# A change to a kernel

A Trainium2 kernel in Tile. Each change is traced through the code before it is run; then its result is given, and at the end why.

## The inputs

From the reference program:

~~~python
D_MODEL = 1024
BATCH = 1
SEQ = 1024
DEPTH = 2
N_MEM = 256
XA_HEADS = 4
XA_HEAD_DIM = D_MODEL // XA_HEADS
GM_CHUNK = 128
GM_INNER = D_MODEL
GM_GROUPS = 8
GM_GROUP_DIM = GM_INNER // GM_GROUPS
RW_HEAD_DIM = 64
RW_HEADS = D_MODEL // RW_HEAD_DIM
RW_DECAY_LORA = max(32, int(round(1.8 * D_MODEL ** 0.5 / 32)) * 32)
RW_AAA_LORA = max(32, int(round(1.8 * D_MODEL ** 0.5 / 32)) * 32)
RW_MV_LORA = max(32, int(round(1.3 * D_MODEL ** 0.5 / 32)) * 32)
RW_GATE_LORA = max(32, int(round(0.6 * D_MODEL ** 0.8 / 32)) * 32)
RW_GN_EPS = 64e-5
NORM_EPS = 1e-12
D_FF = -(-8 * D_MODEL // (3 * 256)) * 256
RMS_EPS = 1e-6
LN_EPS = 1e-5
kernel_name = "gmlp_rwkv7_interleaved_memxattn_sandwich"
_first_inputs = setup_inputs
_narrow_inputs = setup_inputs
~~~

The reference program's inputs, by name, type and shape:

~~~text
x: float32 [1, 1024, 1024]
mem: float32 [1, 256, 1024]
norm_gains: float32 [2, 6, 1024]
mem_norm_gains: float32 [2, 1024]
xa_wq: float32 [2, 1024, 1024]
xa_wkv: float32 [2, 1024, 2048]
xa_wo: float32 [2, 1024, 1024]
ffn_w_in: float32 [2, 1024, 5632]
ffn_w_out: float32 [2, 2816, 1024]
gm_w_in: float32 [1, 1024, 2048]
gm_b_in: float32 [1, 2048]
gm_ln_g: float32 [1, 1024]
gm_ln_b: float32 [1, 1024]
gm_w_s: float32 [1, 8, 128, 128]
gm_b_s: float32 [1, 8, 128]
gm_w_out: float32 [1, 1024, 1024]
rw_mix: float32 [1, 6, 1024]
rw_w_rkv: float32 [1, 3, 1024, 1024]
rw_w0: float32 [1, 1024]
rw_w1: float32 [1, 1024, 64]
rw_w2: float32 [1, 64, 1024]
rw_a0: float32 [1, 1024]
rw_a1: float32 [1, 1024, 64]
rw_a2: float32 [1, 64, 1024]
rw_g1: float32 [1, 1024, 160]
rw_g2: float32 [1, 160, 1024]
rw_k_k: float32 [1, 1024]
rw_k_a: float32 [1, 1024]
rw_r_k: float32 [1, 16, 64]
rw_ln_g: float32 [1, 1024]
rw_ln_b: float32 [1, 1024]
rw_w_o: float32 [1, 1024, 1024]
rw_v0: float32 [0, 1024]
rw_v1: float32 [0, 1024, 32]
rw_v2: float32 [0, 32, 1024]
~~~

## The kernel

This version passes the check below. Parts that the changes do not touch are left out, as marked.

~~~python
from contextlib import ExitStack
import concourse.bass as bass
import concourse.tile as tile
from concourse import mybir
from concourse.masks import make_identity
F32 = mybir.dt.float32
F32R = mybir.dt.float32r
BF16 = mybir.dt.bfloat16
AF = mybir.ActivationFunctionType
ALU = mybir.AluOpType
AX = mybir.AxisListType
PSUM = bass.MemoryType.PSUM
P = 128
S = 1024
D = 1024
KD = D // P
NT = S // P
D_FF = 2816
RMS_EPS = 1e-6
LN_EPS = 1e-5
class Trunk:
    def __init__(self, tc, ctx, I):
# ... lines 23 to 25 left out
        self.const = ep(tc.tile_pool(name="const", bufs=1))
        self.sm = ep(tc.tile_pool(name="sm", bufs=20))
        self.ps = ep(tc.tile_pool(name="ps", bufs=8, space=PSUM))
        self.A = ep(tc.tile_pool(name="A", bufs=32))
        self.ident = self.const.tile([P, P], F32, name="ident")
        make_identity(nc, self.ident)
        self.junk = self.const.tile([P, 512], BF16, name="junk")
        self.ndram = 0
        self.fp32_in = False
        self.tasks = [[], []]
        self.open_main(3, 5, 4)
    def open_main(self, wr, wp, t4, side="right"):
        self.main = ExitStack()
        ep = self.main.enter_context
        self.wr = ep(self.tc.tile_pool(name="wr", bufs=wr, reuse_waits="tile", side=side))
        self.wp = ep(self.tc.tile_pool(name="wp", bufs=wp, reuse_waits="tile", side=side))
        self.t4 = ep(self.tc.tile_pool(name="t4", bufs=t4, reuse_waits="tile", side=side))
        self.gb = ep(self.tc.tile_pool(name="gb", bufs=2, reuse_waits="tile", side=side))
    def close_main(self):
        self.main.close()
    def later(self, task, q=0):
        self.tasks[q].append(task)
    def tick(self, n=1):
        for _ in range(n):
            for q in self.tasks:
                if q:
                    try:
                        next(q[0])
                    except StopIteration:
                        q.pop(0)
    def drain(self, q=None):
        while any(self.tasks) if q is None else self.tasks[q]:
            self.tick()
    def x(self, half):
        while half not in self.xT:
            assert any(self.tasks)
            self.tick()
        return self.xT[half]
    def order(self, n, lead):
        return [(m, 0) for m in range(lead)] + [(m, 1) for m in range(lead)] + [(m, h) for m in range(lead, n) for h in range(2)]
    def a32(self):
        return self.A.tile([P, D], F32, name="a", tag="a")
    def a32r(self):
        return self.A.tile([P, D], F32R, name="a", tag="a")
    def bank(self):
        return self.ps.tile([P, 512], F32, name="ps", tag="ps")
    def small(self, n=1):
        return self.sm.tile([P, n], F32, name="sm", tag="sm")
    def tmp(self):
        return self.t4.tile([P, D], F32, name="t4", tag="t4")
    def dram(self, shape, dtype=F32):
        self.ndram += 1
        return self.tc.dram_tile(shape, dtype, name=f"scr{self.ndram}")
    def split(self, hi, lo, src):
        self.nc.scalar.copy(hi, src)
        self.nc.vector.tensor_sub(lo, src, hi)
    def wsplit(self, dma_pairs):
        nc = self.nc
        raw = self.wr.tile([P, D], F32, name="wr", tag="wr")
        for dst, src in dma_pairs(raw):
            nc.sync.dma_start(dst, src)
        hi = self.wp.tile([P, D], F32R, name="wh", tag="wh")
        lo = self.wp.tile([P, D], F32R, name="wl", tag="wl")
        self.split(hi, lo, raw)
        return hi, lo
    def wcols(self, w, c0):
        def f(raw):
            return [(raw.rearrange("p (k c) -> p k c", k=KD),
                     w[:, c0:c0 + P].rearrange("(k p) c -> p k c", p=P))]
        hi, lo = self.wsplit(f)
        return hi.rearrange("p (k c) -> p k c", k=KD), lo.rearrange("p (k c) -> p k c", k=KD)
    def wrows(self, w, r0, c0=0):
        return self.wsplit(lambda raw: [(raw, w[r0:r0 + P, c0:c0 + D])])
    def mm3(self, out, ah, al, bh, bl, start, stop):
        nc = self.nc
        nc.tensor.matmul(out, lhsT=ah, rhs=bh, start=start, stop=False)
        nc.tensor.matmul(out, lhsT=ah, rhs=bl, start=False, stop=False)
        nc.tensor.matmul(out, lhsT=al, rhs=bh, start=False, stop=stop)
    def wrows2(self, w, r0, c0):
        def f(raw):
            return [(raw.rearrange("p (k c) -> p k c", k=2),
                     w[r0:r0 + 2 * P, c0:c0 + 512].rearrange("(k p) c -> p k c", p=P))]
        hi, lo = self.wsplit(f)
        return hi.rearrange("p (k c) -> p k c", k=2), lo.rearrange("p (k c) -> p k c", k=2)
    def proj_cols(self, w, xT, n=512, rate=1):
        ps = self.bank()
        wh, wl = w
        xh, xl = xT
        for k in range(KD):
            self.mm3(ps[:, :n], wh[:, k, :], wl[:, k, :], xh[k], xl[k], k == 0, k == KD - 1)
            if k % 4 == 3:
                self.tick(rate)
        return ps
    def rows_pass(self, xT, half, w, c0, evac, rate=1):
        xh, xl = xT
        for c in range(2):
            banks = [self.bank() for _ in range(4)]
            for kk in range(KD // 2):
                wh, wl = self.wrows2(w, kk * 2 * P, c0 + c * 512)
                for k2 in range(2):
                    k = 2 * kk + k2
                    for t in range(4):
                        ts_ = slice(t * P, (t + 1) * P)
                        self.mm3(banks[t], xh[k][:, ts_], xl[k][:, ts_], wh[:, k2, :], wl[:, k2, :], k == 0, k == KD - 1)
                    self.tick(rate)
            for t in range(4):
                evac(c, half * 4 + t, banks[t])
    def chunks(self):
        out = []
        for _ in range(2):
            tl = [self.a32r() for _ in range(KD // 2)]
            out.append([tl[k // 2][:, (k % 2) * 512:(k % 2) * 512 + 512] for k in range(KD)])
        return out
# ... lines 139 to 154 left out
    def gain_bc(self, row, g=None):
        if g is None:
            g = self.gb.tile([P, D], F32, name="gb", tag="gb")
        self.nc.sync.dma_start(g, row.partition_broadcast(P))
        return g
    def sumsq(self, ss, src):
        for c in range(2):
            self.nc.scalar.activation(self.junk, src[:, c * 512:c * 512 + 512], AF.Square, accum_out=ss[:, c:c + 1])
    def sums(self, n):
        s = self.small(2 * n)
        return s, s.rearrange("p (c n) -> p c n", c=2)
    def rstd2(self, s, n, scale, eps):
        self.nc.vector.tensor_add(s[:, 0:n], s[:, 0:n], s[:, n:2 * n])
        return self.rstd(s[:, 0:n], scale, eps)
    def turn(self, half, xs):
# ... lines 170 to 174 left out
        else:
            out = self.chunks()
        for k in range(KD):
            ps = self.bank()
# ... lines 179 to 186 left out
    def start(self, x, g):
        self.xT = {}
        def task(half):
# ... lines 190 to 197 left out
            for i in range(4):
# ... lines 199 to 202 left out
                yield
            yield from self.turn(half, xs)
        for half in range(2):
            self.later(task(half))
    def closer(self, gpost_row, xin, xout, gpre_row):
        nc = self.nc
# ... lines 209 to 212 left out
        def close(tiles, hs, s):
            n = len(tiles)
            xr = []
            for t in tiles:
                xr.append(self.tmp())
                nc.sync.dma_start(xr[-1], xin[t * P:(t + 1) * P, :])
            yield
            r = self.rstd2(s, n, 1.0 / D, RMS_EPS)
            yield
            s, s3 = self.sums(n)
            for i, t in enumerate(tiles):
                nc.vector.scalar_tensor_tensor(out=xr[i], in0=hs[i], scalar=r[:, i:i + 1], in1=xr[i], op0=ALU.mult, op1=ALU.add)
                nc.sync.dma_start(xout[t * P:(t + 1) * P, :], xr[i])
                if gpre is not None:
                    self.sumsq(s3[:, :, i], xr[i])
                yield
            if gpre is None:
                return
            r = self.rstd2(s, n, 1.0 / D, RMS_EPS)
            yield
            for i in range(n):
                nc.vector.scalar_tensor_tensor(out=hs[i], in0=xr[i], scalar=r[:, i:i + 1], in1=gpre, op0=ALU.mult, op1=ALU.mult)
            yield
            self.fp32_in = fp32_in
            yield from self.turn(tiles[0] // 4, hs)
        close.gpost, close.follow = gpost, gpre is not None
        return close
    def out_half(self, x, half, w, close, rate=1):
        nc = self.nc
        hs = []
        s, s3 = self.sums(4)
        def evac(c, t, ps):
            i = t % 4
            if c == 0:
                hs.append(self.a32())
            cs = slice(c * 512, c * 512 + 512)
            nc.scalar.activation(self.junk, ps, AF.Square, accum_out=s3[:, c:c + 1, i])
            nc.vector.tensor_mul(hs[i][:, cs], ps, close.gpost[:, cs])
        self.rows_pass(x, half, w, 0, evac, rate)
        return close(range(half * 4, half * 4 + 4), hs, s)
    def out_rows(self, xT, w, close, rate=1):
        task = self.out_half(xT(0), 0, w, close, rate)
        x = xT(1)
        self.later(task)
        self.later(self.out_half(x, 1, w, close, rate))
    def ffn(self, w_in, w_out, mk_close):
        nc = self.nc
# ... lines 260 to 262 left out
        for gi, size in enumerate(sizes):
# ... lines 264 to 287 left out
            for t in range(NT):
# ... lines 289 to 291 left out
                for c in range(2):
# ... lines 293 to 300 left out
                    if last:
                        nc.scalar.activation(self.junk, y[t][:, cs], AF.Square, accum_out=s3[:, c:c + 1, t % n])
                        nc.vector.tensor_mul(y[t][:, cs], y[t][:, cs], close.gpost[:, cs])
                    self.tick()
                if last and t % n == n - 1:
                    self.later(close(range(t - n + 1, t + 1), y[t - n + 1:t + 1], s))
    def params(self, parts):
        nc = self.nc
# ... lines 309 to 316 left out
        out = self.const.tile([P, n], F32, name="pcol")
        nc.vector.tensor_copy(out, ps[:, :n])
        return out
    def gmlp(self, w_in, b_in, ln_b, w_s, b_s, w_out, bu, lng, between, mk_close):
        nc = self.nc
        E = {}
# ... lines 323 to 387 left out
        for half in range(2):
            vs = []
            def evac(c, t, ps):
                cs = slice(c * 512, c * 512 + 512)
                if c == 0:
                    vs.append(self.tmp())
                nc.vector.tensor_add(vs[t % 4][:, cs], ps, bv[:, cs])
            self.rows_pass(self.x(half), half, w_in, D, evac)
            if half == 0:
                between()
                self.later(setup())
            self.later(gate(half, vs))
        prod = [self.chunks(), self.chunks()]
        ws = []
        for m, half in self.order(KD, 4):
            if half == 0:
                ws.append(self.wcols(w_in, m * P))
            ps = self.proj_cols(ws[m], self.x(half))
            while half not in E:
                self.tick()
            nc.scalar.activation(ps, ps, AF.Gelu, bias=bu[:, m:m + 1])
            mixed = E["mixed"]
# ... lines 410 to 448 left out
    def mem_kv(self, mem, wkv):
# ... lines 450 to 453 left out
        for h in range(4):
            kt = self.A.tile([P, 2, 512], F32R, name="a", tag="a")
# ... lines 456 to 461 left out
        for k in range(KD):
            wh, wl = self.wrows(wkv, k * P, D)
            for mt in range(2):
                a = slice(mt * P, (mt + 1) * P)
                for c in range(2):
                    cs = slice(c * 512, c * 512 + 512)
                    self.mm3(banks[mt][c], mk(mh, k)[:, a], mk(ml, k)[:, a], wh[:, cs], wl[:, cs], k == 0, k == KD - 1)
            self.tick()
        for mt in range(2):
            vt = [self.A.tile([P, 4, 256], F32R, name="a", tag="a") for _ in range(2)]
# ... lines 472 to 476 left out
    def xattn(self, kv, wq, wo, mk_close):
        nc = self.nc
        q, ws = [], []
        for m, half in self.order(KD, 4):
# ... lines 481 to 484 left out
            nc.scalar.copy(q[m][:, half * 512:half * 512 + 512], ps)
        self.drain()
        oc = [[[], []], [[], []]]
        scale = 1.0 / 16.0
        def load(half, h):
            kvh, kvl = self.a32r(), self.a32r()
            nc.gpsimd.dma_start(kvh, kv[h, :, 0])
            nc.gpsimd.dma_start(kvl, kv[h, :, 1])
            qh, ql = self.a32r(), self.a32r()
            for dt in range(2):
                ds = slice(dt * 512, dt * 512 + 512)
                self.split(qh[:, ds], ql[:, ds], q[2 * h + dt][:, half * 512:half * 512 + 512])
            return {"kv": (kvh, kvl), "q": (qh, ql)}
# ... lines 498 to 518 left out
        def turn(T, tp):
            if tp == 0:
                T["pt"] = [self.a32r().rearrange("p (m t) -> p m t", m=2) for _ in range(2)]
            p = T["p"][:, tp * 512:tp * 512 + 512]
            pt = self.bank()
            for mc in range(2):
                for i in range(2):
                    nc.tensor.transpose(pt[:, mc * 256 + i * P:mc * 256 + (i + 1) * P],
                                        p[:, i * 256 + mc * P:i * 256 + (mc + 1) * P], self.ident)
            ds = slice(tp * 256, tp * 256 + 256)
            self.split(T["pt"][0][:, :, ds], T["pt"][1][:, :, ds], pt.rearrange("p (m t) -> p m t", m=2))
# ... lines 530 to 559 left out
        for _ in heads(0):
            pass
        self.later(heads(1))
        def xT(half):
            if half == 1:
                self.drain()
            return oc[half]
        self.out_rows(xT, wo, mk_close(), 2)
    def rwkv_consts(self, pool):
        nc = self.nc
        self.mask = pool.tile([P, 2, 1, 64], F32, name="mask")
        nc.gpsimd.memset(self.mask, 1.0)
        for r in (0, 64):
            for c, base in ((0, -1), (1, 0)):
                v = self.mask[r:r + 64, c, 0, :]
                nc.gpsimd.affine_select(out=v, in_=v, pattern=[[1, 64]], base=base, channel_multiplier=-1,
                                        compare_op=ALU.is_ge, fill=0.0)
        self.chunk_on = pool.tile([P, 512], BF16, name="chunk_on")
        nc.gpsimd.memset(self.chunk_on, 1.0)
        nc.gpsimd.memset(self.chunk_on.rearrange("p (c t) -> p c t", t=64)[:, :, 0:1], 0.0)
# ... lines 580 to 593 left out
    def shifted(self, out, half, i, C):
        xh, xl = [], []
        for kk in range(KD // 2):
            for x, y in zip((xh, xl), self.mixed(half, i, kk, C)):
                x += [y[:, :512], y[:, 512:]]
            yield
        out[half] = xh, xl
    def lora_in(self, w, c0, n, reps):
        m = reps * n
        def f(raw):
            v = raw[:, 0:KD * m].rearrange("p (k c) -> p k c", k=KD)
            return [(v[:, :, r * n:r * n + n], w[:, c0:c0 + n].rearrange("(k p) c -> p k c", p=P)) for r in range(reps)]
        nc = self.nc
        raw = self.wr.tile([P, D], F32, name="wr", tag="wr")
        for dst, src in f(raw):
            nc.sync.dma_start(dst, src)
        hi = self.wp.tile([P, D], F32R, name="wh", tag="wh")
        lo = self.wp.tile([P, D], F32R, name="wl", tag="wl")
        self.split(hi[:, :KD * m], lo[:, :KD * m], raw[:, :KD * m])
        return [x[:, :KD * m].rearrange("p (k c) -> p k c", k=KD) for x in (hi, lo)]
    def lora_stack(self, w, r0, n):
        nc = self.nc
        raw = self.wr.tile([P, D], F32, name="wr", tag="wr")
        for r in range(2):
            nc.sync.dma_start(raw[r * n:r * n + n, :], w[r0:r0 + n, :])
        st = self.a32r()
        nc.scalar.copy(st[0:2 * n, :], raw[0:2 * n, :])
        nc.vector.tensor_sub(st[n:2 * n, :], raw[n:2 * n, :], st[n:2 * n, :])
        return st
# ... lines 623 to 646 left out
    def rwkv_keys(self, W, C, d, half, x):
# ... lines 648 to 650 left out
        for m in range(KD):
# ... lines 652 to 658 left out
            nc.sync.dma_start(d["k"][m, :, sl], kt[:, :512])
        self.later(self.rwkv_norms(ssb, d["rn"][:, sl]))
    def rwkv_norms(self, ssb, rn):
        nc = self.nc
# ... lines 663 to 678 left out
    def rwkv_cols(self, w, d, half, x, rate=1):
        nc = self.nc
        for m in range(KD):
            rt = self.tmp()[:, :512]
            ps = self.proj_cols(self.wcols(w, m * P), x, rate=rate)
            nc.scalar.copy(rt, ps)
            nc.sync.dma_start(d[m, :, half * 512:half * 512 + 512], rt)
    def rwkv_rows(self, w, d, half, x):
        nc = self.nc
        vs = []
        def evac(c, t, ps):
            if c == 0:
                vs.append(self.tmp())
            v = vs[t % 4]
            nc.scalar.copy(v[:, c * 512:c * 512 + 512], ps)
            if c == 1:
                nc.sync.dma_start(d[t * P:(t + 1) * P, :], v)
        self.rows_pass(x, half, w, 0, evac)
    def rwkv_project(self, W, C, filler, before_last, D_):
# ... lines 698 to 702 left out
        self.sel = self.const.tile([P, 2], F32, name="sel")
# ... lines 704 to 706 left out
        def lora(i, w1, w2, func, out):
            w = self.lora_in(W[w1], 0, 64, 2)
            th, tl = self.a32r(), self.a32r()
            for half in range(2):
                yield from self.lora_mid(half, i, C, [(w, 64, 2, func, th, tl)])
            st = self.lora_stack(W[w2], 0, 64)
            for m in range(KD):
# ... lines 714 to 721 left out
        def decay(m, sl, ps):
            o = self.tmp()[:, :512]
            nc.scalar.activation(o, ps, AF.Sigmoid, bias=C["w0"][:, m:m + 1])
            nc.sync.dma_start(d["sig"][m, :, sl], o)
# ... lines 726 to 739 left out
        G = {}
        def gate():
            wA = self.lora_in(W["g1"], 0, P, 1)
            wB = self.lora_in(W["g1"], P, 32, 2)
            gt = G["t"] = [self.a32r() for _ in range(4)]
            for half in range(2):
                yield from self.lora_mid(half, 5, C, [(wA, P, 1, AF.Sigmoid, gt[0], gt[1]), (wB, 32, 2, AF.Sigmoid, gt[2], gt[3])])
        xs = [{}, {}, {}]
        units = [(j, half) for j in range(3) for half in range(2)]
        mixes = (1, 2, 0)
        others = {0: lora(3, "w1", "w2", AF.Tanh, decay), 2: lora(4, "a1", "a2", None, rate), 3: gate()}
        def first():
            while 0 not in self.xT:
                yield
            yield from self.shifted(xs[0], 0, 1, C)
        self.later(first(), 1)
        filler()
        for u, (j, half) in enumerate(units):
            if u + 1 < len(units):
                j2, h2 = units[u + 1]
                self.later(self.shifted(xs[j2], h2, mixes[j2], C))
            if u in others:
                self.later(others[u], 1)
            while half not in xs[j]:
                self.tick()
            x = xs[j].pop(half)
            if u == 5:
                self.drain()
                self.hF = None
                before_last()
# ... lines 770 to 775 left out
        def gate_out():
# ... lines 777 to 779 left out
            for m in range(KD):
# ... lines 781 to 789 left out
                nc.sync.dma_start(d["g"][m], o)
                self.tick(2)
        return d, gate_out
    def rwkv_prep(self, R, B, pi, p, half, d, C):
        nc = self.nc
        T = B["T"][pi] = {}
        sl = slice(half * 512, half * 512 + 512)
        ck = lambda x: x.rearrange("p (c t) -> p c t", t=64)
        tt = lambda: R["tt"].tile([P, 512], F32, name="tt", tag="tt")
        ld = {}
        for n in ("sig", "kkn", "b", "km", "r"):
            ld[n] = R["ld"].tile([P, 512], F32, name="ld", tag="ld")
# ... lines 802 to 816 left out
        T["D"] = R["D"].tile([P, 9], F32, name="D", tag="D")
# ... lines 818 to 820 left out
        AR = T["AR"] = self.A.tile([P, 8, 2, 64], F32, name="ar", tag="a")
        trans = lambda shape: R["bk"].tile(shape, F32, name="bk", tag="bk") if "bk" in R else self.A.tile(shape, F32, name="bk", tag="a")
        BK = trans([P, 8, 2, 64])
# ... lines 824 to 833 left out
        T["bo"] = R["D"].tile([P, 8], F32, name="bo", tag="bo")
        nc.scalar.copy(T["bo"], pb[:, 0:8])
        GA = trans([P, 2, 8, 64])
        T["GR"] = self.A.tile([P, 2, 8, 64], F32, name="gr", tag="a")
        T["BT"] = self.A.tile([P, 8, P], F32, name="bt", tag="a")
# ... lines 839 to 859 left out
        UV = T["UV"] = self.A.tile([P, 8, 2, 64], F32, name="uv", tag="a")
# ... lines 861 to 867 left out
                    nc.tensor.matmul(ps[0:64, o:o + 64], lhsT=GA[64:128, h, q * 4 + c, :], rhs=UV[64:128, q * 4 + c, h, :], start=True, stop=True)
            nc.scalar.copy(UV[0:64, q * 4:q * 4 + 4].rearrange("i c h v -> i c (h v)"), ps[0:64].rearrange("i (c n) -> i c n", c=4))
            yield
    def rwkv_batch(self):
        return {"T": [None] * 4,
                "D1": self.dram([2, 4, 2, 8, 32, 32]),
                "D2": self.dram([2, 4, 2, 8, 32, 32]),
                "D3": self.dram([4, 32, 2, 8, 32]), "D4": self.dram([4, 32, 2, 8, 32])}
    def rwkv_solve(self, R, B):
        nc = self.nc
        fl = lambda x: x.rearrange("b p h c i t -> (b p h c) (i t)")
        A = R["inv"].tile([P, 32, 32], F32, name="invA", tag="invA")
        nc.sync.dma_start(A.rearrange("p i t -> p (i t)"), fl(B["D1"]))
        Z = R["inv"].tile([P, 32, 32], F32, name="invZ", tag="invZ")
        nc.gpsimd.memset(Z, 0.0)
        nc.gpsimd.memset(Z.rearrange("p i t -> p (i t)")[:, 0:1024:33], 1.0)
        yield
        pend = None
        for i in range(31):
            for t in range(i + 1, min(i + 3, 32)):
                nc.vector.scalar_tensor_tensor(out=Z[:, 0:i + 1, t], in0=Z[:, 0:i + 1, i], scalar=A[:, i, t:t + 1], in1=Z[:, 0:i + 1, t],
                                               op0=ALU.mult, op1=ALU.add)
            if pend:
                nc.vector.tensor_add(pend[0], pend[0], pend[1])
                pend = None
            n = 29 - i
            if n > 0:
                pr = R["inv"].tile([P, 256], F32, name="invP", tag="invP", bufs=3)[:, 0:(i + 1) * n].rearrange("p (j t) -> p j t", j=i + 1)
                nc.gpsimd.tensor_mul(pr, Z[:, 0:i + 1, i:i + 1].broadcast_to([P, i + 1, n]),
                                     A[:, i:i + 1, i + 3:32].broadcast_to([P, i + 1, n]))
                pend = Z[:, 0:i + 1, i + 3:32], pr
            yield
        X = R["inv"].tile([64, 32, 32], F32, name="invX", tag="invA")
        nc.gpsimd.tensor_copy(X, Z[0:64].rearrange("p j t -> p t j"))
        nc.sync.dma_start(fl(B["D2"]), Z.rearrange("p i t -> p (i t)"))
        for p in range(4):
            nc.sync.dma_start(B["D3"][p].rearrange("i h c t -> (h c) i t"), X[p * 16:p * 16 + 16])
        yield
    def rwkv_merge(self, R, B):
        nc = self.nc
        Ts = B["T"]
        x1 = R["inv"].tile([P, 2, 2, 8, 32], F32, name="x1", tag="invA")
        for i, n in enumerate(("D3", "D4")):
            nc.sync.dma_start(x1[:, i].rearrange("i h c t -> i (h c t)"), B[n].rearrange("p i h c t -> (p i) (h c t)"))
        for pi, T in enumerate(Ts):
            T["Z"] = R["Z"][pi // 2][64 * (pi % 2):64 * (pi % 2) + 64]
            for bl in range(2):
                s = slice(bl * 32, bl * 32 + 32)
                nc.sync.dma_start(T["Z"].rearrange("p h c t -> p (h c) t")[s, :, s], B["D2"][bl, pi].rearrange("h c i t -> i (h c) t"))
        yield
        tt = R["inv"].tile([P, 2, 512], F32, name="x1t", tag="invZ")
        tt = [tt[:, i] for i in range(2)]
        for pi, T in enumerate(Ts):
            r0 = 64 * (pi % 2)
            hi = slice(r0 + 32, r0 + 64)
            p1 = self.bank()
            ps = slice(pi * 32, pi * 32 + 32)
            for h in range(2):
                for c in range(8):
                    o = (h * 8 + c) * 32
                    nc.tensor.matmul(p1[hi, o:o + 32], lhsT=x1[ps, 1, h, c, :], rhs=x1[ps, 0, h, c, :], start=True, stop=True,
                                     tile_position=(pi * 32, r0 + 32))
            nc.scalar.copy(tt[pi // 2][hi, :], p1[hi, :])
            yield
        for pi, T in enumerate(Ts):
            r0 = 64 * (pi % 2)
            lo, hi = slice(r0, r0 + 32), slice(r0 + 32, r0 + 64)
            zt = R["Z"][pi // 2]
            p2 = self.bank()
            for h in range(2):
                for c in range(8):
                    o = (h * 8 + c) * 32
                    nc.tensor.matmul(p2[lo, o:o + 32], lhsT=tt[pi // 2][hi, o:o + 32], rhs=zt[hi, h, c, 32:64], start=True, stop=True,
                                     tile_position=(r0 + 32, r0))
            nc.scalar.copy(zt[lo, :, :, 32:64], p2[lo, :].rearrange("p (h c t) -> p h c t", h=2, c=8))
            yield
    def rwkv_chunks(self, R, B, ps_, half, states):
        nc = self.nc
        Ts = B["T"]
        for pi, p in enumerate(ps_):
            if half == 0:
                states[p] = [R["st"].tile([P, P], F32, name="s", tag=f"s{p}", bufs=2) for _ in range(2)]
                for x in states[p]:
                    nc.gpsimd.memset(x, 0.0)
            else:
                s0, s1 = states[p]
                nc.scalar.activation(s1, s0, AF.Copy, scale=Ts[pi]["D"][:, 8:9])
                states[p] = [s1, s0]
        for c in range(8):
            for pi, p in enumerate(ps_):
                T = Ts[pi]
                AR, UV, Z, BT, GR = T["AR"], T["UV"], T["Z"], T["BT"], T["GR"]
                zr = slice(64 * (pi % 2), 64 * (pi % 2) + 64)
                bk = self.bank()
                rhs, u, sp = bk[zr, 0:128], bk[0:64, 128:256], bk[:, 256:320]
                s0, s1 = states[p]
                first, last = half == 0 and c == 0, half == 1 and c == 7
                rs = R["st"].tile([P, P], F32, name="rs", tag="rs", bufs=4)
                uvc = UV[0:64, c].rearrange("i h v -> i (h v)")
                if first:
                    nc.scalar.copy(rs[zr, :], uvc)
                else:
                    nc.tensor.matmul(rhs, lhsT=AR[:, c, 0, :], rhs=s0, start=True, stop=True)
                    nc.vector.tensor_add(rs[zr, :], rhs, uvc)
                for h in range(2):
                    ho = slice(h * 64, h * 64 + 64)
                    nc.tensor.matmul(u[:, ho], lhsT=Z[:, h, c, :], rhs=rs[zr, ho], start=True, stop=True)
                nc.scalar.copy(uvc, u)
                if not last:
                    for h in range(2):
                        hs = slice(h * 64, h * 64 + 64)
                        nc.tensor.matmul(sp[hs, :], lhsT=BT[:, c, hs], rhs=UV[:, c, h, :], start=True, stop=True)
                to = slice((c % 2) * 64, (c % 2) * 64 + 64)
                yo = bk[to, 320:448]
                if not first:
                    nc.tensor.matmul(yo, lhsT=AR[:, c, 1, :], rhs=s0, start=True, stop=False)
                for h in range(2):
                    nc.tensor.matmul(yo[:, h * 64:h * 64 + 64], lhsT=GR[:, h, c, :], rhs=UV[:, c, h, :], start=first, stop=first or h == 1)
                if not last:
                    dc = T["D"][:, c:c + 1]
                    if first:
                        for h in range(2):
                            hs = slice(h * 64, h * 64 + 64)
                            nc.vector.tensor_scalar_mul(s1[hs, hs], sp[hs, :], dc[hs, :])
                    else:
                        ds = R["st"].tile([P, P], F32, name="ds", tag="ds", bufs=3)
                        nc.scalar.activation(ds, s0, AF.Copy, scale=dc)
                        for h in range(2):
                            hs = slice(h * 64, h * 64 + 64)
                            nc.vector.scalar_tensor_tensor(out=s1[hs, hs], in0=sp[hs, :], scalar=dc[hs, :], in1=ds[hs, hs], op0=ALU.mult, op1=ALU.add)
                nc.scalar.copy(AR[to, c - c % 2].rearrange("i a v -> i (a v)"), yo)
                states[p] = [s1, s0]
                yield
    def rwkv_post(self, R, B, pi, p, half, d, C):
        nc = self.nc
        T = B["T"][pi]
        sl = slice(half * 512, half * 512 + 512)
        last = half == 1 and p >= 4
        ld = lambda n: self.a32()[:, :512] if last else R["po"].tile([P, 512], F32, name=n, tag="po")
        eng = nc.vector if last else nc.gpsimd
        vt, yc = ld("vt"), ld("yc")
        nc.sync.dma_start(vt.rearrange("p (t c) -> p t c", t=4), d["v"][sl, p * P:(p + 1) * P].rearrange("(t p) c -> p t c", p=P))
        yv = T["AR"].rearrange("p (j q) a t -> p j q (a t)", q=2)[:, :, 0, :].rearrange("p j (h v) -> p j h v", h=2)
        mu = self.small(8)
        nc.vector.tensor_reduce(mu.rearrange("p (j h) -> p j h", h=2), yv, axis=AX.X, op=ALU.add)
        nc.vector.tensor_scalar_mul(mu, mu, 1.0 / 64)
        y4 = lambda x: x.rearrange("p (j h v) -> p j h v", j=4, h=2)
        bc = lambda x: x.rearrange("p (j h o) -> p j h o", h=2, o=1).broadcast_to([P, 4, 2, 64])
        eng.tensor_tensor(out=y4(yc), in0=yv, in1=bc(mu), op=ALU.subtract)
        nc.gpsimd.tensor_mul(y4(vt), y4(vt), bc(T["bo"]))
        B["T"][pi] = None
        sq = self.bank()
        nc.scalar.activation(sq, yc, AF.Square)
        yield
        yield
        ss = self.small(8)
        nc.vector.tensor_reduce(ss, sq.rearrange("p (c v) -> p c v", c=8), axis=AX.X, op=ALU.add)
        r = self.rstd(ss, 1.0 / 64, 64e-5)
        nc.gpsimd.tensor_mul(y4(yc), y4(yc), bc(r))
        g = ld("g")
        nc.sync.dma_start(g, d["g"][p, :, sl])
        yield
        yield
        ps = self.bank()
        for t in range(4):
            nc.tensor.transpose(ps[:, t * P:(t + 1) * P], yc[:, t * P:(t + 1) * P], self.ident)
        z = yc
        nc.scalar.activation(z, ps, AF.Identity, scale=C["ln_g"][:, p:p + 1], bias=C["ln_b"][:, p:p + 1])
        pv = self.bank()
        for t in range(4):
            nc.tensor.transpose(pv[:, t * P:(t + 1) * P], vt[:, t * P:(t + 1) * P], self.ident)
        nc.vector.tensor_add(z, z, pv)
        eng.tensor_mul(z, z, g)
        nc.sync.dma_start(d["z"][p, :, sl], z)
        yield
    def rwkv(self, W, C, filler, mk_close):
        nc = self.nc
        batches = [(ps_, half) for half in range(2) for ps_ in ((0, 1, 2, 3), (4, 5, 6, 7))]
        B = [self.rwkv_batch() for _ in batches]
        R, states = {}, {}
        left, top, right = ExitStack(), ExitStack(), ExitStack()
        def pools(stack, side, *nb):
            for n, bufs in nb:
                R[n] = stack.enter_context(self.tc.tile_pool(name="r" + n, bufs=bufs, reuse_waits="tile", side=side))
        def stagger(gens, lag):
            gens = list(gens)
            done = [False] * len(gens)
            n = 0
            while not all(done):
                for i, g in enumerate(gens):
                    if n >= i * lag and not done[i]:
                        try:
                            next(g)
                        except StopIteration:
                            done[i] = True
                n += 1
                yield
        def prep(b):
            return stagger([self.rwkv_prep(R, B[b], pi, p, batches[b][1], D_[0], C) for pi, p in enumerate(batches[b][0])], 6)
        def chunks(b):
            yield from self.rwkv_merge(R, B[b])
            yield from self.rwkv_chunks(R, B[b], *batches[b], states)
        def post(b):
            return stagger([self.rwkv_post(R, B[b], pi, p, batches[b][1], D_[0], C) for pi, p in enumerate(batches[b][0])], 1 if b == 3 else 5)
        def run(*gens, rate=1):
            for g in gens:
                for _ in g:
                    self.tick(rate)
        def gated(half):
            xh, xl = self.chunks()
            for k in range(KD):
                t = R["ld"].tile([P, 512], F32, name="zt", tag="ld")
                nc.sync.dma_start(t, D_[0]["z"][k, :, half * 512:half * 512 + 512])
                self.split(xh[k], xl[k], t)
            return xh, xl
        D_ = []
        def before_last():
            self.close_main()
            pools(left, "left", ("inv", 1), ("D", 8))
            self.rwkv_consts(left.enter_context(self.tc.tile_pool(name="rconst", bufs=1, reuse_waits="tile", side="left")))
            pools(left, "left", ("ld", 7))
            pools(top, "left", ("tt", 4))
            self.open_main(2, 3, 2)
            self.later(prep(0))
        d, gate_out = self.rwkv_project(W, C, filler, before_last, D_)
        self.drain()
        self.later(self.rwkv_solve(R, B[0]))
        gate_out()
        self.close_main()
        pools(top, "left", ("bk", 4))
        pools(right, "right", ("z", 1), ("st", 1), ("po", 3))
        R["Z"] = [R["z"].tile([P, 2, 8, 64], F32, name=f"z{i}", tag=f"z{i}") for i in range(2)]
        for z in R["Z"]:
            nc.gpsimd.memset(z[32:64, :, :, 0:32], 0.0)
            nc.gpsimd.memset(z[96:128, :, :, 0:32], 0.0)
        p1 = prep(1)
        while any(self.tasks):
            next(p1)
            self.tick(2)
        self.later(p1)
        run(chunks(0))
        self.drain()
        self.later(self.rwkv_solve(R, B[1]))
        self.later(post(0), 1)
        run(prep(2))
        self.drain()
        self.later(self.rwkv_solve(R, B[2]))
        run(chunks(1))
        self.drain()
        self.later(post(1), 1)
        self.later(prep(3))
        run(chunks(2))
        self.drain()
        top.close()
        self.open_main(2, 2, 1, "left")
        self.later(self.rwkv_solve(R, B[3]))
        self.later(post(2), 1)
        gain, tmp = self.gain_bc, self.tmp
        self.gain_bc = lambda row: gain(row, self.a32())
        self.tmp = self.a32
        close = mk_close()
        x = gated(0)
        first = self.out_half(x, 0, W["o"], close, 2)
        self.drain()
        self.later(first, 1)
        run(chunks(3))
        self.drain()
        run(post(3))
        x = gated(1)
        self.gain_bc, self.tmp = gain, tmp
        self.close_main()
        right.close()
        left.close()
        self.open_main(3, 5, 4)
        self.later(self.out_half(x, 1, W["o"], close))
    def rwkv_params(self, cols):
        nc = self.nc
        C = {"mix": cols[:, 0:48]}
        for i, n in enumerate(("w0", "a0", "k_k", "k_a", "r_k", "ln_g", "ln_b")):
            C[n] = cols[:, 48 + 8 * i:56 + 8 * i]
        C["omm"] = self.const.tile([P, 48], F32, name="omm")
        nc.vector.tensor_scalar(C["omm"], C["mix"], -1.0, 1.0, op0=ALU.mult, op1=ALU.add)
        C["omka"] = self.const.tile([P, KD], F32, name="omka")
        nc.vector.tensor_scalar(C["omka"], C["k_a"], -1.0, 1.0, op0=ALU.mult, op1=ALU.add)
        return C
def trunk(tc, ctx, I, out):
    T = Trunk(tc, ctx, I)
    ng = I["norm_gains"]
    rows = lambda a: a.rearrange("(m p) -> m p", p=P)
    cols = T.params([rows(I["gm_b_in"][0][:D]), rows(I["gm_ln_g"][0]), I["rw_mix"][0].rearrange("i (m p) -> (i m) p", p=P)]
                    + [rows(I["rw_" + n][0]) for n in ("w0", "a0", "k_k", "k_a")]
                    + [rows(I["rw_r_k"][0].rearrange("h n -> (h n)"))]
                    + [rows(I["rw_" + n][0]) for n in ("ln_g", "ln_b")])
    C = T.rwkv_params(cols[:, 16:])
    W = {"rkv": I["rw_w_rkv"][0], "o": I["rw_w_o"][0]}
    for n in ("w1", "w2", "a1", "a2", "g1", "g2"):
        W[n] = I["rw_" + n][0]
    xs = [I["x"][0]] + [T.dram([S, D]) for _ in range(5)] + [out[0]]
    gains = [ng[i, j] for i in range(2) for j in range(6)] + [None]
    def mk(n):
        def f():
            T.fp32_in = n == 2
            if n == 2:
                mem_in(1)
            return T.closer(gains[2 * n + 1], xs[n], xs[n + 1], gains[2 * n + 2])
        return f
    T.start(xs[0], T.gain_bc(gains[0]))
    kvs = []
    mem = {}
    def mem_in(i):
        mem[i] = []
        T.later(T.mem_in(I["mem"][0], I["mem_norm_gains"][i], mem[i]), i)
    def mem_kv(i):
        while not mem[i]:
            T.tick()
        kvs.append(T.mem_kv(mem[i], I["xa_wkv"][i]))
    for i in range(2):
        if i == 0:
            mem_in(0)
            T.gmlp(I["gm_w_in"][0], I["gm_b_in"][0], I["gm_ln_b"][0], I["gm_w_s"][0], I["gm_b_s"][0], I["gm_w_out"][0],
                   cols[:, 0:8], cols[:, 8:16], lambda: mem_kv(0), mk(0))
        else:
            T.rwkv(W, C, lambda: mem_kv(1), mk(3))
        T.xattn(kvs[i], I["xa_wq"][i], I["xa_wo"][i], mk(3 * i + 1))
        T.ffn(I["ffn_w_in"][i], I["ffn_w_out"][i], mk(3 * i + 2))
    T.drain()
    T.close_main()
_INS = ["x", "mem", "norm_gains", "mem_norm_gains", "xa_wq", "xa_wkv", "xa_wo", "ffn_w_in", "ffn_w_out",
        "gm_w_in", "gm_b_in", "gm_ln_g", "gm_ln_b", "gm_w_s", "gm_b_s", "gm_w_out",
        "rw_mix", "rw_w_rkv", "rw_w0", "rw_w1", "rw_w2", "rw_a0", "rw_a1", "rw_a2", "rw_g1", "rw_g2",
        "rw_k_k", "rw_k_a", "rw_r_k", "rw_ln_g", "rw_ln_b", "rw_w_o"]
def kernel(**inputs):
    import numpy as np
    import concourse.bacc as bacc
    from concourse.bass_utils import run_bass_kernel_spmd
    nc = bacc.Bacc("TRN2", target_bir_lowering=False, num_devices=1)
    arrays, I = {}, {}
    for name in _INS:
        a = np.ascontiguousarray(inputs[name])
        arrays[f"in_{name}"] = a
        I[name] = nc.dram_tensor(f"in_{name}", a.shape, mybir.dt.from_np(a.dtype), kind="ExternalInput").ap()
    out = nc.dram_tensor("out", (1, S, D), F32, kind="ExternalOutput").ap()
    with tile.TileContext(nc, schedule_with_timeline_sim=True) as tc, ExitStack() as ctx:
        trunk(tc, ctx, I, out)
    r = run_bass_kernel_spmd(nc, [arrays], core_ids=[0])
    return r.results[0]["out"]
~~~

## The check

Each version is built for the chip and then run in the instruction-level simulator with its race detector on. The run must end, and the outputs must be finite and agree with the reference within bounds. A version can fail by a data race, a semaphore race, a deadlock, NaN or inf, wrong values, a read of memory that it has not written, or a refusal by the build. The simulator fills memory that was never written with NaN and refuses most reads of bytes that still belong to an earlier tile. Tile gives a tile its slot at its first write; tiles of one tag take their slots in the order in which the code first writes them, while other ready work may be reordered; a deadlock over slots is found when the kernel is built.

## Change 1, to the kernel above

~~~diff
--- before.py
+++ after.py
@@ -1065,7 +1065,6 @@
         def prep(b):
             return stagger([self.rwkv_prep(R, B[b], pi, p, batches[b][1], D_[0], C) for pi, p in enumerate(batches[b][0])], 6)
         def chunks(b):
-            yield from self.rwkv_merge(R, B[b])
             yield from self.rwkv_chunks(R, B[b], *batches[b], states)
         def post(b):
             return stagger([self.rwkv_post(R, B[b], pi, p, batches[b][1], D_[0], C) for pi, p in enumerate(batches[b][0])], 1 if b == 3 else 5)
@@ -1100,27 +1099,24 @@
         for z in R["Z"]:
             nc.gpsimd.memset(z[32:64, :, :, 0:32], 0.0)
             nc.gpsimd.memset(z[96:128, :, :, 0:32], 0.0)
-        p1 = prep(1)
-        while any(self.tasks):
-            next(p1)
-            self.tick(2)
-        self.later(p1)
+        self.drain()
+        self.later(prep(1))
+        run(self.rwkv_merge(R, B[0]))
         run(chunks(0))
         self.drain()
-        self.later(self.rwkv_solve(R, B[1]))
+        run(self.rwkv_solve(R, B[1]))
         self.later(post(0), 1)
         run(prep(2))
         self.drain()
-        self.later(self.rwkv_solve(R, B[2]))
-        run(chunks(1))
-        self.drain()
+        run(self.rwkv_merge(R, B[1]), self.rwkv_solve(R, B[2]), chunks(1))
+        run(self.rwkv_merge(R, B[2]))
         self.later(post(1), 1)
         self.later(prep(3))
         run(chunks(2))
         self.drain()
         top.close()
         self.open_main(2, 2, 1, "left")
-        self.later(self.rwkv_solve(R, B[3]))
+        run(self.rwkv_solve(R, B[3]))
         self.later(post(2), 1)
         gain, tmp = self.gain_bc, self.tmp
         self.gain_bc = lambda row: gain(row, self.a32())
@@ -1130,7 +1126,7 @@
         first = self.out_half(x, 0, W["o"], close, 2)
         self.drain()
         self.later(first, 1)
-        run(chunks(3))
+        run(self.rwkv_merge(R, B[3]), chunks(3))
         self.drain()
         run(post(3))
         x = gated(1)
~~~

### Trace

1. The diff, hunk by hunk.
   - `chunks(b)` loses `yield from self.rwkv_merge(R, B[b])`. It touches x1 (tag invA), x1t (tag invZ), R["Z"], PSUM banks and T["Z"].
   - The `p1 = prep(1)` loop becomes `self.drain()`, `self.later(prep(1))`, `run(self.rwkv_merge(R, B[0]))`. It moves prep(1) (tags a, bk, ld, tt, D, bo) and the tail of solve 0 relative to each other.
   - Solve 1 changes from a queued task to `run(...)` before post(0) and prep(2).
   - Batch 1 becomes `run(merge 1, solve 2, chunks(1))`, then `run(merge 2)`. The drain between chunks(1) and the queueing of post(1) goes.
   - Solve 3 becomes `run(...)` after `open_main(2, 2, 1, "left")`.
   - `run(chunks(3))` becomes `run(merge 3, chunks(3))`.
   - No shape, pool size, operand, engine or matmul flag changes.

2. Is every batch merged exactly once before its chunks? `rwkv_chunks` reads `T["Z"]`, a key set only in `rwkv_merge`. Merge 0 precedes chunks(0). Merge 1 is the first generator in the list that ends with chunks(1), and `for g in gens` exhausts each in turn. Merge 2 precedes chunks(2), and merge 3 heads the list with chunks(3). All four are covered, so there is no missing key.

3. Generators are made early but their bodies run late. `Ts = B["T"]` is taken at the first `next`, and the list is the same object throughout. Each merge needs T to be a dict. Prep(0) was queued in `before_last` and drained after `rwkv_project`. Prep(1) is drained after chunks(0). Prep(2) is run directly. Prep(3) is drained after chunks(2). `B["T"][pi] = None` occurs only in post, which always follows that batch's chunks.

4. Does the solve precede its merge in traced order? Solve 0 is queued before `gate_out()`, and the new `self.drain()` ends it before merge 0. Solve 1 is run whole after prep(1) drained, two statements before merge 1. Solve 2 sits after merge 1 and before chunks(1), so it ends before `run(self.rwkv_merge(R, B[2]))`; its D1 comes from prep(2), already run and drained. Solve 3 is run after prep(3) drained, and merge 3 comes later. D2 and D3 are therefore written, in traced order, before `nc.sync.dma_start(x1[:, i]...` and the `T["Z"]` loads. The lines that write D1 and D4 are in the left-out part of `rwkv_prep`; all of prep precedes each use either way.

5. Tags invA and invZ have one slot each. The new sequence on invA is A0, X0, x1(0), A1, X1, x1(1), A2, X2, x1(2), A3, X3, x1(3). On invZ it is Z0, x1t(0), Z1, x1t(1), Z2, x1t(2), Z3, x1t(3). Can a cycle arise inside one solve? X takes A's slot, and X's copy reads only `Z[0:64]`. A's last reader is the update at i = 30: `range(31, min(33, 32))` gives t = 31 only, on vector, before X is traced. The gpsimd product reading A stops at i = 28, where n = 1. A is released without X, so X gets its slot.

6. Inside merge: x1 waits for X, whose last readers are four D3 DMAs. x1t waits for Z, whose last readers are the copy into X and the D2 DMA. Neither waits on anything in merge. Solve 2 then waits for x1(1), last read by the p1 matmuls at pi = 3, and x1t(1), last read by the p2 matmuls at pi = 3. Those matmuls are all traced before solve 2. The formerly interleaved order of x1(1), A2, Z2, x1t(1) becomes strictly sequential, so the wait graph only loses crossings.

7. R["Z"] is a single pair of tiles shared by every batch. Could merge 2 overwrite values that chunks(1) still needs? Merge 2 is traced after chunks(1) has been exhausted, through `for _ in g`, so its DMA writes follow the reads `lhsT=Z[:, h, c, :]` in program order and Tile records that dependency. Merge 1 likewise follows all of chunks(0), and merge 3 all of chunks(2). The lower-left zero blocks come from the memsets on rows 32:64 and 96:128. Merge DMAs write only the (0:32, 0:32) and (32:64, 32:64) blocks of each 64-row half, while `nc.scalar.copy(zt[lo, :, :, 32:64]` writes the upper-right. The zeros survive and no byte is unwritten.

8. Slots of tag a: 32. A prep keeps AR, GR, BT, UV for four pairs, 16 slots. During chunks(0), batches 0 and 1 hold 32. BK and GA of prep(1) use `R["bk"]`, opened before the first `next` of prep(1). Starting prep(1) later cannot raise this count. Merge and solve take none from A. Prep(2) begins after chunks(0), whose UV, BT and GR of batch 0 free 12 slots; the four AR slots follow post(0), whose `vt` and `yc` use tag po since `last` is false. Does post(0) in turn need anything from prep(2)? Its printed reads are AR, bo, constants and DRAM, so no cycle closes through them. The same count holds for prep(3) with post(1).

9. Tags D and bo have 8 slots each, 4 per batch. Prep(2) reuses batch 0's. Batch 0's D is last read in chunks(0), and bo in post(0). Both are independent of prep(2). For prep(3) the owners are batch 1's, last read in chunks(1) and post(1).

10. PSUM: 8 banks in tag ps. The newly adjacent code is merge 0 with prep(1), through `self.tick(rate)`. p1 is filled, then copied to tt, before the yield; p2 likewise. No printed bank in merge stays open across a yield. The PSUM page of the Trainium skill says two engines may not touch one bank and quadrant at once; each merge matmul has its own bank tile, and the copy depends on it through that tile. In chunks, `bk` is unchanged and also ends before its yield.

11. The removed drain: at `run(self.rwkv_merge(R, B[1]), ...)` the preceding drain has emptied both queues, and nothing is queued until `self.later(post(1), 1)`. Ticks there do nothing, so no work is skipped. Post(1) reads AR finished by chunks(1), and the drain after chunks(2) ends post(1) and prep(3) before `top.close()`.

12. Solve 3 after `open_main`: its tiles are in `R["inv"]`, on the left stack, which stays open until `left.close()` after chunks(3). `gated(0)` reads z of half 0, written by post(0) and post(1), both drained. Post(2) writes half 1 only and is drained before `self.later(first, 1)`. `gated(1)` follows `run(post(3))`.

13. States: chunks run in order 0, 1, 2, 3 as before, so half 1 finds `states[p]`. The arithmetic is unchanged.

14. Weighing: the change mostly removes overlap between solve and other work. The riskiest access is merge 2's rewrite of R["Z"] right behind chunks(1), closed by the exhausted generator in `run` and by Tile's tracking on the same tiles. The remaining doubt is in the left-out lines of `rwkv_prep`. The forecast is a pass.

Verdict before the run: it passes the check (chance of passing: 91 in 100).

### Result

The version passed the check.

## Why change 1 passed

A near version produced NaN or inf:

~~~text
NonfiniteError: scr8_9465 has 16384 nan elements, 100%
~~~

From that version to this one:

~~~diff
--- before.py
+++ after.py
@@ -1100,4 +1100,5 @@
             nc.gpsimd.memset(z[32:64, :, :, 0:32], 0.0)
             nc.gpsimd.memset(z[96:128, :, :, 0:32], 0.0)
+        self.drain()
         self.later(prep(1))
         run(self.rwkv_merge(R, B[0]))
~~~

The most fragile place is the hand-over from solve 0 to merge 0. `self.later(self.rwkv_solve(R, B[0]))` only queues the solve, and the ticks printed in `gate_out` advance it part of the way. The DMAs that write `B["D2"]` and `B["D3"]` stand at the solve's end. `rwkv_merge` issues its reads of both before its first `yield`, and `run` ticks only after a `next`. `self.drain()` right before `self.later(prep(1))` exhausts the queue, so the writes are traced before the reads. In the kernel before the change, `while any(self.tasks)` did that work.

The near version lacks just that drain, and its message is `scr8_9465 has 16384 nan elements, 100%`. One merge load, `B["D2"][bl, pi]`, covers 2·8·32·32 = 16384 elements, so the message fits D2 of batch 0 read before any write. That scr8 is this buffer is likely, not printed. The simulator fills unwritten memory with NaN, and Tile orders conflicting accesses as traced, so a read traced first does not wait for a later write. The deciding rule comes from the code, Tile's tracing and the message.

The other solves are run whole ahead of their merges: `run(self.rwkv_solve(R, B[1]))`, solve 2 in the list before `run(self.rwkv_merge(R, B[2]))`, and `run(self.rwkv_solve(R, B[3]))`.

The trace in hindsight. The forecast was right. Step 4 decided it: "the new `self.drain()` ends it before merge 0" is the line whose absence gave the NaN. One count in that step is false: solve 1 stands "two statements before merge 1", but `self.later(post(0), 1)`, `run(prep(2))` and `self.drain()` lie between, so it is four statements earlier; the order holds. Step 10 has two slips that do not alter its conclusion: "each merge matmul has its own bank tile" is false, since the 16 matmuls of one `pi` share one `p1` or `p2` bank, and merge 0 beside prep(1) is not new, since the kernel before the change already queued `p1` ahead of `run(chunks(0))`, which began with merge 0. Step 14 ranked merge 2's rewrite of R["Z"] riskiest, while the near version broke at merge 0. Steps 4 and 8 touched left-out lines of `rwkv_prep`, as did the doubt in step 14; the pass settles that doubt for the simulator only, and a chip was not run.

To carry over. When a consumer generator is moved out to run by itself, check that the queued task that writes its DRAM scratch is exhausted, by a drain or a direct run, before the consumer's first step is traced.
